# Two-layer adaptively modulated network with convolution, attention, retention and MLP blocks

A Trainium2 kernel in Tile, and a series of changes to it. Each change is traced through the code, then its result is given.

The kernel keeps the residual `res`, the parameters `par` and the modulation `mod` in SBUF, and runs an even layer (gated long convolution and attention), an odd layer (retention) and an MLP for each. Products with the streamed weights are three matmuls over high and low `F32R` parts (`mm3`), and the PSUM banks carry the tags `m`, `a`, `d` and `n`. Weights stream through five `raw` slots on the sync queue and are split by ScalarE and VectorE. The opening, `start`, runs in manual order: it sums squares for the first norm, forms the first modulation by `first_mm`, `first_copy`, `first_turn` and `first_mod`, and interleaves the first projection with the filter network. Waits between engines come from recorded reads and writes of tiles, and slot reuse from the release of a tile after its last access.

## The inputs

The reference program's inputs, by name, type and shape:

~~~text
x: float32 [1, 256, 1024]
c: float32 [1, 1024]
ctx: float32 [1, 256, 1024]
c_ctx: float32 [1024]
ada_w: float32 [2, 1024, 6144]
ada_b: float32 [2, 6144]
norm_mix_g: float32 [2, 1024]
norm_mlp_g: float32 [2, 1024]
mlp_w1: float32 [2, 1024, 4096]
mlp_w2: float32 [2, 4096, 1024]
ev_w_in: float32 [1, 1024, 2304]
ev_w_out: float32 [1, 1024, 1024]
hy_conv_w: float32 [1, 3, 1536]
hy_conv_b: float32 [1, 1536]
hy_w1: float32 [1, 33, 64]
hy_b1: float32 [1, 64]
hy_w2: float32 [1, 64, 64]
hy_b2: float32 [1, 64]
hy_w3: float32 [1, 64, 1024]
hy_freq: float32 [1, 64]
hy_decay: float32 [1, 2, 512]
hy_bias: float32 [1, 512]
attn_sink: float32 [1, 8]
od_w_in: float32 [1, 1024, 8192]
od_w_out: float32 [1, 2048, 1024]
ret_log_rate: float32 [1, 2, 4]
final_g: float32 [1024]
~~~

## The kernel

This version passes the check below. Parts that the changes do not touch are left out, as marked.

~~~python
import math
from contextlib import nullcontext
import numpy as np
import concourse.bass as bass
import concourse.tile as tile
from concourse import mybir
F32 = mybir.dt.float32
F32R = mybir.dt.float32r
BF16 = mybir.dt.bfloat16
AF = mybir.ActivationFunctionType
ALU = mybir.AluOpType
AX = mybir.AxisListType
P = 128
D = 1024
KT = 8
SEQ = 256
TOK = 512
D_FF = 4096
EPS = 1e-6
GRID_W = 64
HY = 512
NFREQ = 256
NEG = -1e30
TWO_PI = 2.0 * math.pi
MAGIC = 1.5 * 2.0**23
RET_HEADS = 4
MLP1_TAGS = ((("qh", "ql"), ("kh0", "kl0")), (("kh1", "kl1"), ("vh", "vl")))
PRIO = 400
NORM_PRIO = 700
START_PRIO = 2000
T2_MLP, T2_EVEN, T2_ODD = 8, 8, 6
EVEN_MORE = 1
ORDER = (0, 4, 1, 5, 2, 3)
SLOT0 = (2, 2, 2)
SLOTS = ((1, 1, 1, 1, 0, 2), (1, 1, 1, 1, 1, 1), (1, 1, 1, 1, 1, 1), (1, 1, 1, 2, 1, 1))
SPREAD2 = 2
SH_A, SC_A, G_A, SH_M, SC_M, G_M = range(6)
PAR = {}
# ... lines 39 to 46 left out
N_PAR = _n
CST = {}
# ... lines 49 to 52 left out
N_CST = _n
def unit_list():
    u = []
    def a(name, kts, c0):
        u.append((name, tuple(kts), tuple(range(c0, c0 + 128))))
    def b(name, cols, js=range(4)):
        for j in js:
            u.append((name, (2 * j, 2 * j + 1), tuple(cols)))
    def mlp(layer):
        def w1(g):
            if g == 0:
                b(f"w1_{layer}", range(512))
            for m in range(4 if g == 0 else 0, 8):
                a(f"w1_{layer}", range(8), g * 1024 + m * 128)
        def w2(g):
            for m in range(8):
                a(f"w2_{layer}", range(8 * g, 8 * g + 8), m * 128)
# ... lines 70 to 75 left out
    def qcols(t):
        return [*range(iq + 64 * t, iq + 64 * t + 64), *range(iq + 64 * (4 + t), iq + 64 * (4 + t) + 64)]
# ... lines 78 to 99 left out
def od_out_units(u, hd):
    for mp in range(4):
        u.append(("od_out", tuple(range(4 * hd, 4 * hd + 4)), tuple(range(256 * mp, 256 * mp + 256))))
class Build:
    def __init__(self, tc, I, out, dbg=None):
        self.tc, self.nc, self.I, self.out, self.dbg = tc, tc.nc, I, out, dbg
        nc = self.nc
        self.V, self.S, self.G, self.PE = nc.vector, nc.scalar, nc.gpsimd, nc.tensor
        self.queue, self.los = [], []
        self.engines = {mybir.EngineType.PE, mybir.EngineType.Activation, mybir.EngineType.DVE}
        self.n_units = len(unit_list())
        self.unit_made = 0
    def dump(self, name, ap):
        if self.dbg is not None and name in self.dbg:
            self.nc.sync.dma_start(self.dbg[name], ap)
    def mm(self, o, lhsT, rhs, start, stop):
        return self.PE.matmul(o, lhsT=lhsT, rhs=rhs, start=start, stop=stop)
    def mm3(self, o, lhs, rhs, first, last):
        (lh, ll), (rh, rl) = lhs, rhs
        self.mm(o, lh, rh, first, False)
        self.mm(o, lh, rl, False, False)
        self.last_mm = self.mm(o, ll, rh, False, last).ins
    def tt(self, o, a, b, op, eng=None):
        return (eng or self.V).tensor_tensor(o, a, b, op=op)
    def lo(self, o, x, hi, eng=None):
        return self.tt(o, x, hi.bitcast(F32), ALU.subtract, eng)
    def psm(self):
        return self.ps.tile([P, 512], F32, tag="m", name="psm", bufs=3)
    def psa(self):
        return self.ps.tile([P, 512], F32, tag="a", name="psa", bufs=3)
    def four(self):
        return [self.psm(), self.psm(), self.psm(), self.psa()]
    def psd(self):
        return self.ps.tile([P, 512], F32, tag="d", name="psd", bufs=1)
    def psn(self):
        return self.ps.tile([P, 512], F32, tag="n", name="psn", bufs=1)
    def t2(self, n=512):
        return self.tmp2.tile([P, n], F32, tag="t2", name="t2", bufs=self.n_t2)
    def nq(self):
        return self.tmp.tile([P, 512], F32, tag="nq", name="nq", bufs=4)
    def raw(self, src):
        t = self.wp.tile([P, 1024], F32, tag="raw", name="raw", bufs=5)
        self.last_dma = self.nc.sync.dma_start(t, src).ins
        return t
    def unit_raw(self):
        src = self.raw(self.I["w"][self.unit_made])
        self.unit_made += 1
        return src
    def make_unit(self, src=None):
        with self.tc.high_priority(PRIO):
            src = src or self.unit_raw()
            hi = self.wp.tile([P, 1024], F32R, tag="wh", name="wh", bufs=3)
            lo = self.wp.tile([P, 1024], F32R, tag="wl", name="wl", bufs=3)
            self.S.copy(hi, src)
            self.lo(lo, src, hi)
        return hi, lo
    def make_ahead(self):
        if self.unit_made < self.n_units:
            self.queue.append(self.make_unit())
    def unit(self, ahead=2):
        while len(self.queue) < ahead and self.unit_made < self.n_units:
            self.queue.append(self.make_unit())
        return self.queue.pop(0)
    def ada_mm(self, ps, kt, j, n, rhs):
        self.PE.matmul(
            ps[32 * j : 32 * j + 32, 0:n], lhsT=self.csil[:, kt, :], rhs=rhs,
            start=kt == 0, stop=kt == 7, tile_position=(0, 32 * j),
        )
    def ada_out(self, layer, ps, n, runs):
        sb = self.tmp.tile([P, n], F32, tag="ad", name="ad", bufs=1)
# ... lines 170 to 186 left out
    def first_mm(self, kt):
        ps = self.psd()
        for s in range(4):
            for j in range(4):
                c = 512 * (s % 2) + P * j
                self.PE.matmul(
                    ps[32 * j : 32 * j + 32, 0:P], lhsT=self.csil[:, s + 4 * (j // 2), :], rhs=self.first_in[kt][s // 2][c // 512][:, c % 512 : c % 512 + P],
                    start=s == 0, stop=s == 3, tile_position=(0, 32 * j),
                )
        return ps
    def first_copy(self, ps):
        sb = self.tmp.tile([P, P], F32, tag="ad", name="ad", bufs=1)
        self.S.copy(sb, ps[:, 0:P])
        return sb
    def first_turn(self, ps, sb):
        self.mm(ps[:, 0:4], sb, self.cst[:, CST["sel"][0] : CST["sel"][1]], True, True)
    def first_mod(self, ps, kt):
        m = self.mod[0][:, SH_A : SC_A + 1, kt]
        p0 = PAR["ada_b0"][0]
        bias = self.par[:, p0 : p0 + 16].rearrange("p (v k) -> p v k", v=2)[:, :, kt : kt + 1].to_broadcast([P, 2, 2])
        self.tt(m, ps[:, 0:4].rearrange("p (v i) -> p v i", v=2), bias, ALU.add)
        g0 = PAR["mix_g0"][0] + kt
        c = self.mod[0][:, SC_A, kt]
        self.V.tensor_scalar(c, c, 1.0, self.par[:, g0 : g0 + 1], op0=ALU.add, op1=ALU.mult)
# ... lines 211 to 222 left out
    def ada_rows(self, layer, vec, n):
        for kt in range(KT):
            src = self.raw(self.I["adat"][layer, vec, kt])
            for i in range(n):
                junk = self.tmp2.tile([P, 1024], F32, tag="ac", name="ac", bufs=2)
# ... lines 228 to 239 left out
    def more(self, n=1):
        for _ in range(n):
            while self.adas:
                try:
                    if next(self.adas[0]):
                        return
                    break
                except StopIteration:
                    self.adas.pop(0)
    def all_adas(self):
        while self.adas:
            self.more()
    def square(self, kt, g):
        sq = self.nq()
        self.S.activation(sq[:, g], self.res[:, kt, g], AF.Square)
        return sq
    def sums(self, T, n):
        acc = self.nq()
        g = slice(0, T)
        first = self.square(0, g)
        for kt in range(1, n):
            sq = self.square(kt, g)
            self.tt(acc[:, g], (first if kt == 1 else acc)[:, g], sq[:, g], ALU.add)
        return acc
    def rstd(self, acc, n, g, psr):
        rs = self.rstd_first(acc, n, g)
        self.across(rs, (g.stop - g.start) // P, psr[:, g], self.nq())
        return psr[:, g]
    def rstd_first(self, acc, n, g):
        return self.inv_sqrt(self.rstd_sums(self.rstd_parts(acc, n, g), g), (g.stop - g.start) // P, D)
    def rstd_parts(self, acc, n, g):
        for kt in range(n, KT - 1):
            sq = self.square(kt, g)
            self.tt(acc[:, g], acc[:, g], sq[:, g], ALU.add)
        return [acc] + ([self.square(KT - 1, g)] if n < KT else [])
    def rstd_sums(self, parts, g, ps=None):
        nt = (g.stop - g.start) // P
        ps = self.psa() if ps is None else ps
        for i, x in enumerate(parts):
            for t in range(nt):
                ts = slice(g.start + t * P, g.start + t * P + P)
                self.mm(ps[:, 2 * t : 2 * t + 2], x[:, ts], self.ones[:, 0:2], i == 0 and t == 0, i == len(parts) - 1 and t == nt - 1)
        return ps[:, 0 : 2 * nt].rearrange("p (t x) -> p t x", x=2)[:, :, 0]
    def across(self, rs, n, ps, dg):
        self.mm(ps, self.ones, self.diagonal(rs, n, dg), True, True)
    def diagonal(self, rs, n, dg):
        dg = dg[:, : n * P]
        self.tt(
            dg.rearrange("p (t j) -> p t j", t=n),
            self.ident.unsqueeze(1).to_broadcast([P, n, P]),
            rs.unsqueeze(2).to_broadcast([P, n, P]), ALU.mult,
        )
        return dg
    def inv_sqrt(self, x, n, count, eps=EPS):
        V = self.V
        v, r, a = (self.small.tile([P, 4], F32, tag=f"nw{i}", name="nw")[:, :n] for i in range(3))
        self.S.activation(r, x, AF.Sqrt, bias=self.eps if eps else 0.0, scale=1.0 / count)
        V.tensor_scalar(v, x, 1.0 / count, eps, op0=ALU.mult, op1=ALU.add)
        V.reciprocal(r, r)
        V.scalar_tensor_tensor(a, r, -0.5, r, op0=ALU.mult, op1=ALU.mult)
        self.tt(a, a, v, ALU.mult)
        V.scalar_tensor_tensor(r, a, 1.5, r, op0=ALU.add, op1=ALU.mult)
        return r
    def modulated(self, layer, sh, sc, psr, h, kts, g, new):
        mod = self.mod[layer]
        parts = []
        for kt in kts:
            t = new()
            for i in range(2):
                s = slice(max(g.start, SEQ * i), min(g.stop, SEQ * i + SEQ))
                if s.start < s.stop:
                    parts.append((kt, t, s, mod[:, sc, kt, i : i + 1], mod[:, sh, kt, i : i + 1]))
        for kt, t, s, a, b in parts:
            r = psr[:, s.start - g.start : s.stop - g.start]
            self.V.scalar_tensor_tensor(t[:, s], self.res[:, kt, s], a, r, op0=ALU.mult, op1=ALU.mult)
            self.last_act = self.S.activation(h[kt][0][:, s], t[:, s], AF.Identity, bias=b).ins
            self.los.append((h[kt], t, s, b))
            self.lows(2)
    def lows(self, lag=0):
        while len(self.los) > lag:
            h, t, s, b = self.los.pop(0)
            self.last_lo = self.V.scalar_tensor_tensor(h[1][:, s], t[:, s], b, h[0][:, s].bitcast(F32), op0=ALU.add, op1=ALU.subtract).ins
    def norm_late(self, layer, sh, sc, h, part):
        lat = slice(0, SEQ)
        mod = self.mod[layer]
        dg = self.nq()
        self.V.memset(dg[:, SEQ : SEQ + 2], 1.0 / P)
        for i, (hi, lo) in enumerate(self.h_whole):
# ... lines 328 to 337 left out
        with self.tc.manual_schedule(engines={mybir.EngineType.PE}):
# ... lines 339 to 346 left out
            self.rms = self.tmp2.tile([P, SEQ + 2], F32, tag="diff", name="rms", bufs=1)
            with self.tc.high_priority(NORM_PRIO):
                self.S.copy(self.rms, ps[:, : SEQ + 2])
    def norm_proj(self, layer, sh, sc, h, part):
        lat, ctx = slice(0, SEQ), slice(SEQ, TOK)
        acc, both, late = self.begun
        prio = lambda: self.tc.high_priority(NORM_PRIO)
        def mod(g, *kts, flush=False):
            with prio():
                self.modulated(layer, sh, sc, both if g is lat else other, h, kts, g, self.nq if flush else self.t2)
                if flush:
                    self.lows()
# ... lines 359 to 390 left out
    def split(self, pool, tag, src, n):
        hi = pool.tile([P, n], F32R, tag=tag, name="hi")
        lo = pool.tile([P, n], F32R, tag=tag, name="lo")
        self.S.copy(hi, src)
        self.lo(lo, src, hi)
        return hi, lo
    def add_res(self, ps, layer, vec, m, g):
        for i in range(2):
            s = slice(max(g.start, SEQ * i), min(g.stop, SEQ * i + SEQ))
            if s.start < s.stop:
                r = self.res[:, m, s]
                self.V.scalar_tensor_tensor(r, ps[:, s], self.mod[layer][:, vec, m, i : i + 1], r, op0=ALU.mult, op1=ALU.add)
# ... lines 403 to 418 left out
    def proj_k(self, h, pss, kts, first, last, u=None, x0=0, ms=range(4)):
        wh, wl = u or self.unit()
        for x, kt in enumerate(kts):
            for m in ms:
                c = (x + x0) * 512 + m * 128
                self.mm3(pss[m], (wh[:, c : c + 128], wl[:, c : c + 128]), h[kt], first and x == 0, last and x == len(kts) - 1)
    def proj_a(self, h, T, ps=None, u=None, g=None, kts=range(8), first=0, last=7):
        ps = self.psm() if ps is None else ps
        wh, wl = u or self.unit()
        g = g or slice(0, T)
        for kt in kts:
            c = kt * 128
            self.mm3(ps[:, g], (wh[:, c : c + 128], wl[:, c : c + 128]), (h[kt][0][:, g], h[kt][1][:, g]), kt == first, kt == last)
        return ps
# ... lines 433 to 459 left out
    def mlp(self, layer, T, spread=0, pool=None):
        tc = self.tc
        with nullcontext(pool) if pool else tc.tile_pool(name="mlp", bufs=1, reuse_waits="tile") as pool:
            if layer == 0:
                self.tmp2, self.n_t2 = pool, T2_MLP
                self.cond = pool.tile([P, 2, 1024], F32, tag="cond", name="cond")
                self.nc.sync.dma_start(self.cond, self.I["ccrow"])
            TW = T if layer == 0 else T + 2
# ... lines 468 to 480 left out
            def evac(g, m, ps):
                if m == 0:
                    tags = [("hh", "hl")] * 2 if layer == 0 else MLP1_TAGS[g % 2]
                    hid[g] = [[pool.tile([P, 4 * T], F32R, tag=x, name="hid", bufs=1 if layer else 4) for x in pair] for pair in tags]
# ... lines 485 to 493 left out
                def rest():
                    if layer:
                        self.S.activation(q[:, :T], q[:, :T], AF.Relu, bias=q[:, T : T + 1])
                        self.S.activation(q[:, :T], q[:, :T], AF.Square)
                    self.S.copy(hh[:, sl], q[:, :T])
                    self.lo(hl[:, sl], q[:, :T], hh[:, sl])
# ... lines 500 to 530 left out
    def h_tiles(self, pool, T):
        h = []
        self.h_whole = []
        for i in range(2):
            hh = pool.tile([P, 4 * T], F32R, tag=f"hx{i}", name="hx")
            hl = pool.tile([P, 4 * T], F32R, tag=f"hy{i}", name="hy")
            self.h_whole.append((hh, hl))
            h += [(hh[:, j * T : j * T + T], hl[:, j * T : j * T + T]) for j in range(4)]
        return h
    def sine(self, o, ps, par):
        V = self.V
        fr, b = par
        a = self.nq()[:, :P]
        k = self.nq()[:, :P]
        V.tensor_scalar(a, ps, b, fr, op0=ALU.add, op1=ALU.mult)
        yield
        V.tensor_scalar(k, a, 1.0 / TWO_PI, MAGIC, op0=ALU.mult, op1=ALU.add)
        yield
        V.tensor_scalar(k, k, MAGIC, None, op0=ALU.subtract)
        yield
        c1 = 6.28125
        c2 = float(np.float32(np.round((TWO_PI - c1) * 2**21) / 2**21))
        c3 = float(np.float32(TWO_PI - c1 - c2))
        for c in (c1, c2, c3):
            V.scalar_tensor_tensor(a, k, -c, a, op0=ALU.mult, op1=ALU.add)
            yield
        lim = 3.1415925
        V.tensor_scalar(a, a, lim, -lim, op0=ALU.min, op1=ALU.max)
        self.S.activation(o, a, AF.Sin)
    def start_loads(self, pool):
        nc, I = self.nc, self.I
        self.hp = pool.tile([P, 256], F32, tag="c2", name="hyp")
        nc.scalar.dma_start(self.hp, I["hyp"])
        nc.scalar.dma_start(self.cst, I["cst"])
        self.first_in = {}
        self.first_w = []
        def ada0(kt, tiles):
            parts = []
            for i, t in enumerate(tiles):
                n = t.shape[-1]
                c, o = divmod(i * n, 1024)
                self.last_load = nc.sync.dma_start(t, I["ada0"][kt, c, :, o : o + n]).ins
                parts += [t[:, 512 * j : 512 * j + 512] for j in range(n // 512)]
            self.first_in[kt] = parts[:2], parts[2:]
        def raw(n):
            return [self.wp.tile([P, 1024], F32, tag="raw", name="raw", bufs=5) for _ in range(n)]
        def unit(halves=False):
            t = raw(1)[0]
            for x in range(2 if halves else 1):
                g = slice(512 * x, 512 * x + 512) if halves else slice(0, 1024)
                nc.sync.dma_start(t[:, g], I["w"][self.unit_made, :, g])
                if x == 0 and halves:
                    yield
            self.unit_made += 1
            self.first_w.append(t)
            yield
        whole = lambda *tags: [pool.tile([P, 1024], F32, tag=x, name="ada0") for x in tags]
        ada0(0, raw(2))
        u = unit(True)
        next(u)
        ada0(1, raw(2))
        next(u)
        ada0(2, whole("hr", "hi"))
        self.hid = pool.tile([P, 256], F32, tag="c2", name="hid")
        yield
        next(unit())
        x0 = pool.tile([P, 2, 1024], F32, tag="x0", name="ada0")
        ada0(3, [x0[:, 0], x0[:, 1]])
        self.row = pool.tile([P, 1536], F32, tag="pt", name="row")
        ada0(4, whole("pt", "pt"))
        next(unit())
        self.w3 = pool.tile([P, 1024], F32, tag="pt", name="w3")
        nc.sync.dma_start(self.row, I["hyrow"])
        nc.sync.dma_start(self.w3, I["w3"])
        for kt in (5, 6):
            ada0(kt, [pool.tile([P, 512], F32, tag="c2", name="ada0") for _ in range(4)])
        yield
        next(unit())
        ada0(7, raw(2))
        yield
    def start(self, pool, h, loads):
        tc, nc, V, S, G = self.tc, self.nc, self.V, self.S, self.G
        next(loads)
        hp = self.hp
        lat, ctx = slice(0, SEQ), slice(SEQ, TOK)
        everything = slice(0, TOK)
        engines = {mybir.EngineType.PE, mybir.EngineType.Activation, mybir.EngineType.DVE, mybir.EngineType.SP}
        b1, b2, fr = (self.par[:, PAR["hy"][0] + i : PAR["hy"][0] + i + 1] for i in range(3))
        t0 = CST["tneg"][0]
        dexp = pool.tile([P, 2, 2, 512], F32, tag="zt", name="dexp")
        ht = self.ht = pool.tile([P, 2, 2, 512], F32, tag="zt", name="ht")
        hid = self.hid
        half = [slice(64 * t, 64 * t + 64) for t in range(2)]
        ws = {}
        def steps(g, n=99):
            for _ in range(n):
                next(g, 0)
        with tc.manual_schedule(engines=engines):
            sq = {}
            def square(kt):
                sq[kt] = self.t2()
                S.activation(sq[kt], self.res[:, kt], AF.Square)
            def add(a, b):
                self.tt(sq[a], sq[a], sq.pop(b), ALU.add)
            def table(f):
                S.activation(self.small.tile([P, 4], F32, tag="pre", name="pre")[:, 0:1], self.eps, f)
            def weights_hi(kt):
                j, x = kt // 2, kt % 2
                if x == 0:
                    ws[j] = [self.wp.tile([P, 1024], F32R, tag=t, name=n, bufs=3) for t, n in (("wh", "hi"), ("wl", "lo"))]
                c = slice(512 * x, 512 * x + 512)
                S.copy(ws[j][0][:, c], self.first_w[j][:, c])
            def weights_lo(kt):
                j, x = kt // 2, kt % 2
                c = slice(512 * x, 512 * x + 512)
                self.lo(ws[j][1][:, c], self.first_w[j][:, c], ws[j][0][:, c])
            def layer(lhs, rhs):
                ps = self.psm()
                for t in range(2):
                    self.PE.matmul(ps[half[t], :P], lhsT=lhs[half[t]], rhs=rhs[half[t]], start=True, stop=True, tile_position=(64 * t, 64 * t))
                return ps
            table(AF.Silu)
            pm = layer(hp[:, 0:64], hp[:, 64:192])
            sine = self.sine(hid[:, 0:P], pm[:, :P], (fr, b1))
            steps(sine)
            c0 = PAR["cc"][0]
            S.activation(self.csil[:, :, 0:2], self.par[:, c0 : c0 + 16].rearrange("p (k i) -> p k i", i=2), AF.Silu)
            square(0)
            pm = layer(hp[:, 192:256], hid[:, 0:P])
            square(1)
            add(0, 1)
            sine = self.sine(hid[:, P : 2 * P], pm[:, :P], (fr, b2))
            steps(sine, 6)
            square(2)
            square(3)
            steps(sine)
            add(2, 3)
            square(4)
            add(0, 2)
            square(5)
            add(4, 5)
            square(6)
            add(0, 4)
            square(7)
            table(AF.Sqrt)
            sums = self.rstd_sums([sq[6], sq[0], sq[7]], everything, self.psa())
            ps = self.first_mm(0)
            next(loads)
            w3, row = self.w3, self.row
            rs = self.inv_sqrt(sums, 4, D)
            sb = self.first_copy(ps)
            weights_hi(0)
            psr = self.psn()
            dg = self.t2()
            for t, g in enumerate((lat, ctx)):
                self.diagonal(rs[:, 2 * t : 2 * t + 2], 2, dg[:, g])
                if t == 0:
                    self.first_turn(ps, sb)
                self.mm(psr[:, g], self.ones, dg[:, g], True, True)
            self.first_mod(ps, 0)
            def begin(kt, g=None):
                self.modulated(0, SH_A, SC_A, psr, h, (kt,), everything, self.nq)
            begin(0)
            weights_lo(0)
            self.lows()
            ps = self.first_mm(1)
            sb = self.first_copy(ps)
            weights_hi(1)
            pss = self.four()
            def product(kt, a, b):
                w, x = ws[kt // 2], h[kt]
                for m in range(4):
                    c = (kt % 2) * 512 + m * P
                    self.mm(pss[m], w[a][:, c : c + P], x[b], kt == 0 and a == 0 and b == 0, kt == 7 and b == 1)
            def hts(i):
                psh = [self.psa(), self.psa()]
                for t in range(2):
                    self.PE.matmul(psh[t], lhsT=hid[half[t], P : 2 * P], rhs=w3[half[t], 512 * i : 512 * i + 512], start=True, stop=True, tile_position=(64 * t, 0))
                for t in range(2):
                    self.tt(ht[:, t, i], psh[t], dexp[:, t, i], ALU.mult)
            acc = None
            for kt in range(8):
                if kt == 0:
                    product(kt, 0, 0)
                    self.first_turn(ps, sb)
                    self.first_mod(ps, 1)
                    weights_lo(1)
                    next(loads)
                if kt < 7:
                    begin(kt + 1)
                    self.lows()
                if kt:
                    product(kt, 0, 0)
                product(kt, 1, 0)
                if kt < 6:
                    ps = self.first_mm(kt + 2)
                    sb = self.first_copy(ps)
                    weights_hi(kt + 2)
                    weights_lo(kt + 2)
                product(kt, 0, 1)
                if kt < 6:
                    self.first_turn(ps, sb)
                    self.first_mod(ps, kt + 2)
                if kt == 3:
                    table(AF.Exp)
                    S.activation(row[:, 0:1024], row[:, 0:1024], AF.Abs)
                if kt in (4, 5):
                    t = kt - 4
                    for i in range(2):
                        S.activation(dexp[:, t, i], row[:, 512 * i : 512 * i + 512], AF.Exp, scale=self.cst[:, t0 + t : t0 + t + 1])
                if kt in (5, 6):
                    i = kt - 5
# ... lines 743 to 745 left out
                    for t in range(2):
                        x = self.t2()
                        S.activation(x, ht[:, t, i], AF.Square)
                        if acc is None:
                            acc = x
                        else:
# ... lines 752 to 754 left out
    def filter_norm(self, pool):
        nc, V, S, G = self.nc, self.V, self.S, self.G
        ht = self.ht
        rs = self.inv_sqrt(self.rstd_sums([self.ht_sums], slice(0, 512), self.psd()), 4, 1, 0.0)
        yield 1
        rn = self.nq()
        psr = self.psd()
# ... lines 762 to 764 left out
        eo = pool.tile([P, 2, 2, 512], F32, tag="zt", name="eo")
# ... lines 766 to 768 left out
    def filter(self, pool):
# ... lines 770 to 773 left out
        self.hr = pool.tile([P, 2, 512], F32, tag="hr", name="hr")
        self.hi = pool.tile([P, 2, 512], F32, tag="hi", name="hi")
        self.hn = pool.tile([P, 512], F32, tag="hn", name="hn")
        def spec(o, tab, which, ft, real):
            ps = self.psm()
            for t in range(2):
                self.mm(ps, dft[:, tab, t, ft * 128 : ft * 128 + 128], eo[:, which, t], t == 0, t == 1)
            a = self.t2()
            self.tt(a, ps, rn, ALU.mult)
            if real:
                self.tt(a, a, bias, ALU.add)
            S.activation(o, a, AF.Copy, scale=self.cst[:, w0 + ft : w0 + ft + 1])
# ... lines 786 to 797 left out
    def conv(self, ps, idx, u=None):
        w0, b0 = PAR["conv_w"][0], PAR["conv_b"][0]
        w = [self.par[:, w0 + 12 * j + idx : w0 + 12 * j + idx + 1] for j in range(3)]
        u = self.t2() if u is None else u
        self.S.activation(u, ps, AF.Identity, scale=w[1], bias=self.par[:, b0 + idx : b0 + idx + 1])
        pv = ps.rearrange("p (g t) -> p g t", g=2)
        uv = u.rearrange("p (g t) -> p g t", g=2)
        self.V.scalar_tensor_tensor(uv[:, :, 1:], pv[:, :, :-1], w[0], uv[:, :, 1:], op0=ALU.mult, op1=ALU.add)
        self.V.scalar_tensor_tensor(uv[:, :, :-1], pv[:, :, 1:], w[2], uv[:, :, :-1], op0=ALU.mult, op1=ALU.add)
        return u
    def rope2d(self, ps, pool):
        return self.rope2d_of(self.rope2d_in(ps), pool)
    def rope2d_in(self, ps):
        x = self.t2()
        self.S.copy(x, ps)
        return x
    def rope2d_of(self, x, pool):
        sw = self.t2()
        lat = x[:, :SEQ]
        self.V.stream_shuffle(sw[:, :SEQ], lat, mask=[(i + 16) % 32 for i in range(32)])
        self.tt(sw[:, :SEQ], sw[:, :SEQ], self.rope[:, 1], ALU.mult)
        self.tt(lat, lat, self.rope[:, 0], ALU.mult)
        self.tt(lat, lat, sw[:, :SEQ], ALU.add)
        return self.split(pool, "c2", x, 512)
    def even(self):
        tc, nc, V, S, G, I = self.tc, self.nc, self.V, self.S, self.G, self.I
        with tc.tile_pool(name="even", bufs=1, reuse_waits="tile") as pool0:
            class Sized:
                bufs = {"c2": 10, "zt": 2, "x0": 1, "y": 4, "pt": 4}
                def tile(self, shape, dt, tag, name):
                    return pool0.tile(shape, dt, tag=tag, name=name, bufs=self.bufs.get(tag, 1))
            pool = Sized()
            self.tmp2, self.n_t2 = pool0, T2_EVEN
            self.rope = pool.tile([P, 2, SEQ], F32, tag="rope", name="rope")
            self.mask = pool.tile([P, 2, P], BF16, tag="mask", name="mask")
            self.identb = pool.tile([P, P], BF16, tag="identb", name="identb")
            hy = [pool.tile([P, 2048], F32R, tag="y", name="hy") for _ in range(4)]
            cols = lambda kt: slice((kt % 4) * 512, (kt % 4) * 512 + 512)
            h = [(hy[2 * (kt // 4)][:, cols(kt)], hy[2 * (kt // 4) + 1][:, cols(kt)]) for kt in range(8)]
            everything = slice(0, TOK)
            loads = self.start_loads(pool)
            pss = self.start(pool, h, loads)
            self.first_prio.close()
            with tc.issue_after(self.last_load):
                self.dft_raw = pool.tile([P, 2, 2, 256], F32, tag="x0", name="dftraw")
                nc.sync.dma_start(self.dft_raw, I["dft"])
                nc.sync.dma_start(self.rope, I["rope2"])
                mask_f = self.t2(256)
                nc.sync.dma_start(mask_f, I["mask2"])
            V.tensor_copy(self.mask, mask_f.rearrange("p (a b) -> p a b", a=2))
            V.tensor_copy(self.identb, self.ident)
            pk, pv, pq0, pq1 = pss
            q = [None] * 4
            self.qs = q
            zt, x1, x0, cat = [], {}, None, [None] * 8
            Y, tabs, pss = {}, [], []
            table = lambda n: [x[:, P * n : P * n + P] for x in tabs]
            vz = pool.tile([P, 4, P], F32, tag="v", name="v")
            later = []
            def turn(i, z):
                if not zt:
                    zt.extend(pool.tile([P, 4, 512], F32R, tag="zt", name="zt") for _ in range(2))
                pz = self.psm()
                for t in range(4):
                    self.PE.transpose(pz[:, t * P : t * P + P], z[:, t * P : t * P + P], self.ident)
                pz3 = pz.rearrange("p (t c) -> p t c", t=4)
                cs = slice(P * i, P * i + P)
                S.copy(zt[0][:, :, cs], pz3)
                self.lo(zt[1][:, :, cs], pz3, zt[0][:, :, cs])
            def item(n):
                nonlocal x0
                ps, u = self.psm(), self.unit()
                self.proj_a(h, TOK, ps, u, kts=range(4))
                yield
                self.proj_a(h, TOK, ps, u, kts=range(4, 8))
                before, later[:] = later[:], []
# ... lines 874 to 885 left out
                else:
                    if x0 is None:
                        x0 = pool.tile([P, 4, 512], F32, tag="x0", name="x0")
# ... lines 889 to 894 left out
            with tc.manual_schedule(engines={mybir.EngineType.PE}):
# ... lines 896 to 914 left out
                def halves():
                    for n in range(2, 14):
                        yield from item(n)
                        if n == 2:
                            yield from self.filter(pool)
                def spectrum(g, ft):
                    if ft == 0:
                        Y[g] = [pool.tile([P, 2, 2, 512], F32R, tag="y", name="y") for _ in range(2)]
# ... lines 923 to 938 left out
                def spectra():
                    raw = self.raw(I["dft2"])
                    tabs.extend(pool.tile([P, 1024], F32R, tag="pt", name="dft") for _ in range(2))
# ... lines 942 to 946 left out
                    for x in ORDER:
                        if x < 4:
                            spectrum(x // 2, x % 2)
                        else:
                            u = u or self.unit()
                            self.proj_k(cat, pss, (x,), x == 4, False, u, x - 4)
                        yield
                def fills():
                    yield from halves()
                    yield from spectra()
                fill = fills()
                def slot(n=1):
                    for _ in range(n):
                        next(fill, 0)
                for x in range(3):
                    heads[0][0][x]()
# ... lines 963 to 972 left out
                    heads[n][2]()
                for _ in range(99):
                    slot()
            S.activation(self.small.tile([P, 4], F32, tag="pre", name="pre"), self.last_sm, AF.Sqrt)
            y = {}
            def back(g):
                ab = [self.psa(), self.psa()]
                for x, ps in enumerate(ab):
                    for ft in range(2):
                        ri = (x + ft) % 2
                        self.mm3(ps, table(4 + 2 * ft + ri), (Y[g][0][:, ft, ri], Y[g][1][:, ft, ri]), ft == 0, ft == 1)
                y[g], b = [self.t2(), self.t2()], self.t2()
                S.copy(b, ab[1])
                for o, op in zip(y[g], (ALU.add, ALU.subtract)):
                    self.tt(o, ab[0], b, op)
            back(0)
            self.proj_k(cat, pss, (6, 7), False, False)
            back(1)
            ch = pool.tile([P, 4, 512], F32R, tag="zt", name="ch")
            cl = pool.tile([P, 4, 512], F32R, tag="zt", name="cl")
            for ct in range(4):
                ps = self.psa()
                for g in range(2):
                    for x in range(2):
                        o = (2 * g + x) * P
                        self.PE.transpose(ps[:, o : o + P], y[g][x][:, ct * P : ct * P + P], self.ident)
                u = self.t2()
                ps4 = ps.rearrange("p (g x t) -> p g x t", g=2, x=2)
                u4, x4 = (v.rearrange("p (g x t) -> p g x t", g=2, x=2) for v in (u, x0[:, ct]))
# ... lines 1002 to 1016 left out
    def attention(self, pool, t, k, vz, cat):
        V, S = self.V, self.S
        half = [slice(64 * u, 64 * u + 64) for u in range(2)]
        e = [[], []]
        st = [[self.small.tile([P, 4], F32, tag=f"at{i}", name="at", bufs=4) for i in range(4)] for _ in range(2)]
# ... lines 1022 to 1064 left out
        def turn(x):
            if not turned:
                turned.extend(pool.tile([P, 6, SEQ], F32, tag="pt", name="pt") for _ in range(2))
# ... lines 1068 to 1082 left out
        def values():
            ps = self.psn()
            for keys, n, cols in ((range(4), 4, slice(0, SEQ)), (range(2, 4), 2, slice(SEQ, 512))):
                for i, kt in enumerate(keys):
                    for u in range(2):
                        self.PE.matmul(
                            ps[half[u], cols], lhsT=vz[:, kt, half[u]], rhs=turned[u][:, kt if n == 4 else kt + 2],
                            start=i == 0, stop=i == n - 1, tile_position=(0, 64 * u),
                        )
            cat[4 + t] = self.split(pool, "c2", ps, 512)
        return [lambda x=x: scores(x) for x in range(3)], [lambda x=x: turn(x) for x in range(3)], values
    def odd(self, stop=False):
        tc, nc, V, S, G, I = self.tc, self.nc, self.V, self.S, self.G, self.I
        with tc.tile_pool(name="odd", bufs=1, reuse_waits="tile") as pool:
            self.tmp2, self.n_t2 = pool, T2_ODD
            h = self.h_tiles(pool, TOK)
            rope = pool.tile([P, 6, SEQ], F32, tag="rope", name="rope1")
            nc.sync.dma_start(rope, I["rope1"])
            diff = pool.tile([P, 2, 512], F32, tag="diff", name="diff")
            nc.sync.dma_start(diff, I["diff"])
            tri = pool.tile([P, 2, P], F32, tag="tri", name="tri")
            nc.sync.dma_start(tri, I["tri"])
            lg = pool.tile([P, 8], F32, tag="lg", name="lg")
# ... lines 1106 to 1122 left out
            def heads_qk(hd):
# ... lines 1124 to 1131 left out
                qh = pool.tile([P, 2, 2, SEQ], F32R, tag="qh", name="qh")
                ql = pool.tile([P, 2, 2, SEQ], F32R, tag="ql", name="ql")
                k = [
                    (pool.tile([P, 2, TOK], F32R, tag=f"kh{d}", name="kh"), pool.tile([P, 2, TOK], F32R, tag=f"kl{d}", name="kl"))
# ... lines 1136 to 1138 left out
                def put(hi, lo, x):
                    S.copy(hi, x)
                    self.lo(lo, x, hi)
# ... lines 1142 to 1154 left out
            def values():
# ... lines 1156 to 1164 left out
                vh = pool.tile([P, 4, 512], F32R, tag="vh", name="vh")
                vl = pool.tile([P, 4, 512], F32R, tag="vl", name="vl")
# ... lines 1167 to 1170 left out
            def scores(hd, q, k):
                out = []
                for d in range(2):
                    E = self.t2()
# ... lines 1175 to 1182 left out
                    sh = pool.tile([P, 896], F32R, tag=f"sh{d}", name="sh")
                    sl = pool.tile([P, 896], F32R, tag=f"sl{d}", name="sl")
# ... lines 1185 to 1199 left out
            def gates():
                sg = pool.tile([P, 2, 2, 512], F32, tag="sg", name="sg")
# ... lines 1202 to 1218 left out
            def outs(s, v, sg):
                for t in range(2):
                    ss = self.small.tile([P, 4], F32, tag="ss", name="ss")[:, :2]
# ... lines 1222 to 1234 left out
            def yt(sg):
                yh = pool.tile([P, 4, SEQ], F32R, tag="yh", name="yth", bufs=2)
                yl = pool.tile([P, 4, SEQ], F32R, tag="yl", name="ytl", bufs=2)
# ... lines 1238 to 1296 left out
    def run(self, stop=None):
        tc, nc, V, S, G, I = self.tc, self.nc, self.V, self.S, self.G, self.I
        from contextlib import ExitStack
        with ExitStack() as es:
            self.keep = es.enter_context(tc.tile_pool(name="keep", bufs=1))
            self.small = es.enter_context(tc.tile_pool(name="small", bufs=2))
            self.tmp = es.enter_context(tc.tile_pool(name="tmp", bufs=1))
            self.wp = es.enter_context(tc.tile_pool(name="wp", bufs=3))
            self.ps = es.enter_context(tc.tile_pool(name="ps", bufs=4, space=bass.MemoryType.PSUM))
# ... lines 1306 to 1308 left out
            self.par = keep.tile([P, N_PAR], F32, tag="par", name="par")
            self.cst = keep.tile([P, N_CST], F32, tag="cst", name="cst")
            self.res = keep.tile([P, KT, TOK], F32, tag="res", name="res")
            for k0, k1 in ((0, 2), (2, 4), (4, 6), (6, 7), (7, 8)):
                nc.sync.dma_start(self.res[:, k0:k1], I["x"][:, k0:k1])
            nc.scalar.dma_start(self.par, I["par"])
            self.ident = self.cst[:, CST["ident"][0] : CST["ident"][1]]
            self.ones = keep.tile([P, P], F32, tag="ones", name="ones")
            V.memset(self.ones, 1.0)
            self.eps = keep.tile([P, 1], F32, tag="eps", name="eps")
            V.memset(self.eps, EPS)
            self.csil = keep.tile([P, KT, 32], F32, tag="csil", name="csil")
            V.memset(self.csil, 0.0)
            self.nsink = keep.tile([P, 8], F32, tag="nsink", name="nsink")
            s0 = PAR["sink"][0]
            V.tensor_scalar(self.nsink, self.par[:, s0 : s0 + 8], -1.0, None, op0=ALU.mult)
            self.mod = [keep.tile([P, 6, KT, 2], F32, tag=f"mod{i}", name="mod") for i in range(2)]
            G.memset(self.mod[1], 0.0)
            self.even()
# ... lines 1328 to 1337 left out
    def final(self, hs):
        lat = slice(0, SEQ)
        f0 = PAR["fin_g"][0]
        banks = [[self.psa(), self.psa()], [self.psa(), self.psn()]]
        scaled = {}
        sums = self.psd()
        def product(m):
            ps = self.proj_a(hs, SEQ)
            with self.tc.high_priority(NORM_PRIO):
                self.add_res(ps, 1, G_M, m, lat)
        def scale(m):
            with self.tc.high_priority(NORM_PRIO):
                scaled[m] = self.t2(SEQ)
                g = self.par[:, f0 + m : f0 + m + 1]
                if m < 7:
                    self.S.activation(scaled[m], self.res[:, m, lat], AF.Copy, scale=g)
                else:
                    self.V.tensor_scalar(scaled[m], self.res[:, m, lat], g, None, op0=ALU.mult)
        def turn(m):
            for t in range(2):
                c = (m % 4) * P
                self.PE.transpose(banks[t][m // 4][:, c : c + P], scaled[m][:, t * P : t * P + P], self.ident)
# ... lines 1360 to 1377 left out
        with self.tc.high_priority(NORM_PRIO):
            rs = self.inv_sqrt(sums, 2, D)
            for t in range(2):
                y = self.wp.tile([P, 1024], F32, tag="raw", name="y", bufs=5)
# ... lines 1382 to 1439 left out
def arrange(a):
    f = {}
    def feat(v):
        return np.asarray(v).reshape(-1, P).T
# ... lines 1444 to 1448 left out
    f["ccrow"] = np.tile(np.stack([a["c"][0], a["c_ctx"]])[None], (P, 1, 1))
# ... lines 1450 to 1452 left out
    def put(name, v):
        par[:, PAR[name][0] : PAR[name][1]] = v
# ... lines 1455 to 1462 left out
    put("sink", np.tile(a["attn_sink"], (P, 1)))
    put("rate", np.tile(a["ret_log_rate"][0].reshape(1, 8), (P, 1)))
    par[:, PAR["hy"][0] : PAR["hy"][1]] = np.tile(np.stack([a["hy_b1"][0], a["hy_b2"][0], a["hy_freq"][0]], 1), (2, 1))
# ... lines 1466 to 1472 left out
    f["w3"] = np.tile(a["hy_w3"][0], (2, 1))
    f["hyrow"] = np.tile(np.concatenate([a["hy_decay"][0].reshape(-1), a["hy_bias"][0].reshape(-1)])[None], (P, 1))
# ... lines 1475 to 1495 left out
def kernel(**inputs):
# ... lines 1497 to 1500 left out
    I = {
        n: nc.dram_tensor(f"in_{n}", v.shape, mybir.dt.from_np(v.dtype), kind="ExternalInput").ap()
        for n, v in arrays.items()
    }
    out = nc.dram_tensor("out", (2, P, D), F32, kind="ExternalOutput").ap()
# ... lines 1506 to 1510 left out
~~~

## The check

Each version is built for the chip and then run in the instruction-level simulator with its race detector on. The run must end, and the outputs must be finite and agree with the reference within bounds. A version can fail by a data race (a PSUM bank conflict among them), a semaphore race, a deadlock, NaN or inf, wrong values, a read of memory that it has not written, or a refusal by the build. The simulator fills memory that was never written with NaN and refuses most reads of bytes that still belong to an earlier tile. Tile gives a tile its slot at its first write; tiles of one tag take their slots in the order in which the code first writes them, while other ready work may be reordered; a deadlock over slots is found when the kernel is built.

## Change 1, to the kernel above

~~~diff
--- before.py
+++ after.py
@@ -292,12 +292,14 @@
         return dg
     def inv_sqrt(self, x, n, count, eps=EPS):
         V = self.V
-        v, r, a = (self.small.tile([P, 4], F32, tag=f"nw{i}", name="nw")[:, :n] for i in range(3))
-        self.S.activation(r, x, AF.Sqrt, bias=self.eps if eps else 0.0, scale=1.0 / count)
-        V.tensor_scalar(v, x, 1.0 / count, eps, op0=ALU.mult, op1=ALU.add)
-        V.reciprocal(r, r)
-        V.scalar_tensor_tensor(a, r, -0.5, r, op0=ALU.mult, op1=ALU.mult)
-        self.tt(a, a, v, ALU.mult)
+        r, a = (self.small.tile([P, 4], F32, tag=f"nw{i}", name="nw")[:, :n] for i in range(2))
+        if eps:
+            self.S.activation(r, x, AF.Abs_reciprocal_sqrt, bias=self.eps, scale=1.0 / count)
+        else:
+            self.S.activation(r, x, AF.Sqrt, bias=0.0, scale=1.0 / count)
+            V.reciprocal(r, r)
+        V.scalar_tensor_tensor(a, r, -0.5 / count, r, op0=ALU.mult, op1=ALU.mult)
+        V.scalar_tensor_tensor(a, x, count * eps, a, op0=ALU.add, op1=ALU.mult)
         V.scalar_tensor_tensor(r, a, 1.5, r, op0=ALU.add, op1=ALU.mult)
         return r
     def modulated(self, layer, sh, sc, psr, h, kts, g, new):
@@ -560,8 +562,8 @@
     def start_loads(self, pool):
         nc, I = self.nc, self.I
         self.hp = pool.tile([P, 256], F32, tag="c2", name="hyp")
-        nc.scalar.dma_start(self.hp, I["hyp"])
-        nc.scalar.dma_start(self.cst, I["cst"])
+        nc.sync.dma_start(self.hp, I["hyp"])
+        nc.sync.dma_start(self.cst, I["cst"])
         self.first_in = {}
         self.first_w = []
         def ada0(kt, tiles):
@@ -645,49 +647,50 @@
                 c = slice(512 * x, 512 * x + 512)
                 self.lo(ws[j][1][:, c], self.first_w[j][:, c], ws[j][0][:, c])
             def layer(lhs, rhs):
-                ps = self.psm()
+                ps = self.psa()
                 for t in range(2):
                     self.PE.matmul(ps[half[t], :P], lhsT=lhs[half[t]], rhs=rhs[half[t]], start=True, stop=True, tile_position=(64 * t, 64 * t))
                 return ps
             table(AF.Silu)
-            pm = layer(hp[:, 0:64], hp[:, 64:192])
-            sine = self.sine(hid[:, 0:P], pm[:, :P], (fr, b1))
-            steps(sine)
+            g0 = self.par[:, PAR["mix_g0"][0] : PAR["mix_g0"][1]]
+            V.tensor_scalar(g0, g0, -0.5 / D, None, op0=ALU.mult)
+            sums = self.psn()
+            square(0)
+            square(1)
+            add(0, 1)
+            square(2)
+            square(3)
             c0 = PAR["cc"][0]
             S.activation(self.csil[:, :, 0:2], self.par[:, c0 : c0 + 16].rearrange("p (k i) -> p k i", i=2), AF.Silu)
-            square(0)
-            pm = layer(hp[:, 192:256], hid[:, 0:P])
-            square(1)
-            add(0, 1)
-            sine = self.sine(hid[:, P : 2 * P], pm[:, :P], (fr, b2))
-            steps(sine, 6)
-            square(2)
-            square(3)
-            steps(sine)
+            self.mm(sums, self.ones, sq[0], True, False)
             add(2, 3)
             square(4)
-            add(0, 2)
             square(5)
+            pm = layer(hp[:, 0:64], hp[:, 64:192])
+            self.mm(sums, self.ones, sq[2], False, False)
             add(4, 5)
             square(6)
-            add(0, 4)
             square(7)
-            table(AF.Sqrt)
-            sums = self.rstd_sums([sq[6], sq[0], sq[7]], everything, self.psa())
+            self.mm(sums, self.ones, sq[4], False, False)
+            add(6, 7)
+            self.mm(sums, self.ones, sq[6], False, True)
+            table(AF.Abs_reciprocal_sqrt)
+            sine = self.sine(hid[:, 0:P], pm[:, :P], (fr, b1))
+            steps(sine, 6)
             ps = self.first_mm(0)
             next(loads)
             w3, row = self.w3, self.row
-            rs = self.inv_sqrt(sums, 4, D)
-            sb = self.first_copy(ps)
+            psr, r0, q = self.t2(), self.t2(), self.t2()
+            for g in (lat, ctx):
+                S.activation(r0[:, g], sums[:, g], AF.Abs_reciprocal_sqrt, bias=self.eps, scale=1.0 / D)
+                S.activation(q[:, g], r0[:, g], AF.Square)
+                V.scalar_tensor_tensor(q[:, g], sums[:, g], D * EPS, q[:, g], op0=ALU.add, op1=ALU.mult)
+                V.scalar_tensor_tensor(psr[:, g], q[:, g], -3.0 * D, r0[:, g], op0=ALU.add, op1=ALU.mult)
+                if g is lat:
+                    sb = self.first_copy(ps)
+                    self.first_turn(ps, sb)
+            self.first_mod(ps, 0)
             weights_hi(0)
-            psr = self.psn()
-            dg = self.t2()
-            for t, g in enumerate((lat, ctx)):
-                self.diagonal(rs[:, 2 * t : 2 * t + 2], 2, dg[:, g])
-                if t == 0:
-                    self.first_turn(ps, sb)
-                self.mm(psr[:, g], self.ones, dg[:, g], True, True)
-            self.first_mod(ps, 0)
             def begin(kt, g=None):
                 self.modulated(0, SH_A, SC_A, psr, h, (kt,), everything, self.nq)
             begin(0)
@@ -697,6 +700,8 @@
             sb = self.first_copy(ps)
             weights_hi(1)
             pss = self.four()
+            table(AF.Sin)
+            steps(sine)
             def product(kt, a, b):
                 w, x = ws[kt // 2], h[kt]
                 for m in range(4):
@@ -727,6 +732,10 @@
                     sb = self.first_copy(ps)
                     weights_hi(kt + 2)
                     weights_lo(kt + 2)
+                if kt == 0:
+                    pm = layer(hp[:, 192:256], hid[:, 0:P])
+                if kt == 1:
+                    steps(self.sine(hid[:, P : 2 * P], pm[:, :P], (fr, b2)))
                 product(kt, 0, 1)
                 if kt < 6:
                     self.first_turn(ps, sb)
@@ -973,7 +982,7 @@
                     heads[n][2]()
                 for _ in range(99):
                     slot()
-            S.activation(self.small.tile([P, 4], F32, tag="pre", name="pre"), self.last_sm, AF.Sqrt)
+            S.activation(self.small.tile([P, 4], F32, tag="pre", name="pre"), self.last_sm, AF.Abs_reciprocal_sqrt)
             y = {}
             def back(g):
                 ab = [self.psa(), self.psa()]
~~~

This change computes the normalisation with `Abs_reciprocal_sqrt`, sums squares in one `psn` bank, keeps `psr` in SBUF, moves two loads to the sync queue and reorders the sine work. Two things are to be checked: whether the -0.5 / D multiplied into `g0` exactly cancels the factor left in `psr` for every reader of `mix_g0`, and whether the reordered `psa`, `nq` and `t2` tiles always find free slots.

`q` is (sums + D * EPS) * r0², and `psr` is (q - 3.0 * D) * r0. One Newton step on v = sums / D + EPS is r0 * (1.5 - 0.5 * v * r0²). Since q = D * v * r0², `psr` times -0.5 / D is that step. D is 1024, so the factor is a power of two and rounds nothing. In the printed lines the reader of `mix_g0` is `first_mod`, which reads `self.par[:, g0 : g0 + 1]` for `kt` 0 to 7, behind the scaling in DVE order, and `begin` hands the same `psr` to all eight `modulated` calls, where `a` and `r` multiply.

The `a` tiles are `pm`, the last bank of `four()` and the second `pm`: three for `bufs=3`. `hts`, which needs the `dexp` of `kt` 4 and 5, reuses the two `pm` banks, each already read by its first sine step. Of four `nq` slots, the open sine and `begin(0)` use three. Eight squares fill the eight `t2` slots, and the `add` calls and `sums` matmuls consume them before `r0`, `q` and `psr` are written. `hid` now takes its `c2` slot after the eight `ada0` tiles of `kt` 5 and 6, but `first_mm(0)`, which frees two `raw` slots for the two unit loads ahead of them, no longer stands behind a reader of `hid`.

Verdict: it passes the check.

Result: the version passed the check.

## Change 2, on top of change 1

~~~diff
--- before.py
+++ after.py
@@ -651,30 +651,37 @@
                 for t in range(2):
                     self.PE.matmul(ps[half[t], :P], lhsT=lhs[half[t]], rhs=rhs[half[t]], start=True, stop=True, tile_position=(64 * t, 64 * t))
                 return ps
+            idle = self.psa()
+            def fill(n):
+                for _ in range(n):
+                    self.mm(idle[:, 0:P], self.ones, self.ones, True, True)
             table(AF.Silu)
-            g0 = self.par[:, PAR["mix_g0"][0] : PAR["mix_g0"][1]]
-            V.tensor_scalar(g0, g0, -0.5 / D, None, op0=ALU.mult)
+            fill(12)
             sums = self.psn()
             square(0)
             square(1)
             add(0, 1)
             square(2)
             square(3)
-            c0 = PAR["cc"][0]
-            S.activation(self.csil[:, :, 0:2], self.par[:, c0 : c0 + 16].rearrange("p (k i) -> p k i", i=2), AF.Silu)
             self.mm(sums, self.ones, sq[0], True, False)
+            fill(3)
             add(2, 3)
             square(4)
             square(5)
+            self.mm(sums, self.ones, sq[2], False, False)
             pm = layer(hp[:, 0:64], hp[:, 64:192])
-            self.mm(sums, self.ones, sq[2], False, False)
+            fill(1)
             add(4, 5)
             square(6)
             square(7)
             self.mm(sums, self.ones, sq[4], False, False)
             add(6, 7)
             self.mm(sums, self.ones, sq[6], False, True)
+            c0 = PAR["cc"][0]
+            S.activation(self.csil[:, :, 0:2], self.par[:, c0 : c0 + 16].rearrange("p (k i) -> p k i", i=2), AF.Silu)
             table(AF.Abs_reciprocal_sqrt)
+            g0 = self.par[:, PAR["mix_g0"][0] : PAR["mix_g0"][1]]
+            V.tensor_scalar(g0, g0, -0.5 / D, None, op0=ALU.mult)
             sine = self.sine(hid[:, 0:P], pm[:, :P], (fr, b1))
             steps(sine, 6)
             ps = self.first_mm(0)
@@ -683,20 +690,23 @@
             psr, r0, q = self.t2(), self.t2(), self.t2()
             for g in (lat, ctx):
                 S.activation(r0[:, g], sums[:, g], AF.Abs_reciprocal_sqrt, bias=self.eps, scale=1.0 / D)
+                if g is ctx:
+                    sb = self.first_copy(ps)
+                    fill(2)
+                    self.first_turn(ps, sb)
                 S.activation(q[:, g], r0[:, g], AF.Square)
                 V.scalar_tensor_tensor(q[:, g], sums[:, g], D * EPS, q[:, g], op0=ALU.add, op1=ALU.mult)
                 V.scalar_tensor_tensor(psr[:, g], q[:, g], -3.0 * D, r0[:, g], op0=ALU.add, op1=ALU.mult)
-                if g is lat:
-                    sb = self.first_copy(ps)
-                    self.first_turn(ps, sb)
             self.first_mod(ps, 0)
             weights_hi(0)
+            fill(4)
             def begin(kt, g=None):
                 self.modulated(0, SH_A, SC_A, psr, h, (kt,), everything, self.nq)
             begin(0)
             weights_lo(0)
             self.lows()
             ps = self.first_mm(1)
+            fill(5)
             sb = self.first_copy(ps)
             weights_hi(1)
             pss = self.four()
@@ -855,6 +865,8 @@
                 nc.sync.dma_start(mask_f, I["mask2"])
             V.tensor_copy(self.mask, mask_f.rearrange("p (a b) -> p a b", a=2))
             V.tensor_copy(self.identb, self.ident)
+            s0 = PAR["sink"][0]
+            V.tensor_scalar(self.nsink, self.par[:, s0 : s0 + 8], -1.0, None, op0=ALU.mult)
             pk, pv, pq0, pq1 = pss
             q = [None] * 4
             self.qs = q
~~~

This change adds filler matmuls into an `idle` bank, reorders the `csil`, `g0`, `layer` and `first_turn` work, and writes `nsink` again in `even`. Two things are to be checked: whether `idle`, `pm` and the bank taken by `four()` fit the three `psa` slots in manual order, and whether `csil` and the scaled `g0` are written before `first_mm` and `first_mod` read them.

`fill(12)` first writes `idle`, `layer(hp[:, 0:64], hp[:, 64:192])` writes `pm`, and `four()` takes three `m` banks and one `a` bank. That is three `a` tiles for `bufs=3`. The next one is the second `layer` at `kt == 0`. PE has then passed `fill(5)`, the last access of `idle`, and `pm` was read by the first sine step, so the slot depends only on earlier instructions. The fillers write a bank of their own, so the accumulation in `sums`, of tag `n`, is untouched.

The `AF.Silu` activation of `csil` is written after the last `sums` matmul and before `ps = self.first_mm(0)`; the recorded read makes PE wait for it. The scaling of `g0` stands ahead of `first_mod(ps, 0)` in DVE order. In the `ctx` pass `first_copy` precedes `first_turn`, and `first_mod` follows the loop. The `nsink` line in `even` negates the same `sink` columns as the one in `run`, so both writes agree.

Verdict: it passes the check.

Result: the version passed the check.

## Change 3, on top of change 2

~~~diff
--- before.py
+++ after.py
@@ -1332,7 +1332,7 @@
             self.res = keep.tile([P, KT, TOK], F32, tag="res", name="res")
             for k0, k1 in ((0, 2), (2, 4), (4, 6), (6, 7), (7, 8)):
                 nc.sync.dma_start(self.res[:, k0:k1], I["x"][:, k0:k1])
-            nc.scalar.dma_start(self.par, I["par"])
+            nc.sync.dma_start(self.par, I["par"])
             self.ident = self.cst[:, CST["ident"][0] : CST["ident"][1]]
             self.ones = keep.tile([P, P], F32, tag="ones", name="ones")
             V.memset(self.ones, 1.0)
@@ -1341,8 +1341,6 @@
             self.csil = keep.tile([P, KT, 32], F32, tag="csil", name="csil")
             V.memset(self.csil, 0.0)
             self.nsink = keep.tile([P, 8], F32, tag="nsink", name="nsink")
-            s0 = PAR["sink"][0]
-            V.tensor_scalar(self.nsink, self.par[:, s0 : s0 + 8], -1.0, None, op0=ALU.mult)
             self.mod = [keep.tile([P, 6, KT, 2], F32, tag=f"mod{i}", name="mod") for i in range(2)]
             G.memset(self.mod[1], 0.0)
             self.even()
~~~

This change moves the `par` load from the scalar queue to the sync queue and drops the `nsink` computation in `run`, leaving the one in `even`. Two things are to be checked: whether every reader of `par`, including the in-place `g0` scaling, is ordered after the load on its new queue, and whether the remaining `nsink` write precedes every read of `nsink`.

On the sync queue the `par` load follows five loads into `res`, and all six fill tiles of the `keep` pool, so none waits for a slot. The manual SP order in `start` concerns only the later parts of `start_loads`. The readers in `start` are recorded after the load, first the `csil` activation on ScalarE, then `V.tensor_scalar(g0, g0, -0.5 / D, None, op0=ALU.mult)` on VectorE. The in-place scaling both reads and overwrites what the DMA wrote, so it waits for the completion of that DMA. Each `first_mod` is recorded behind the scaling on the same engine and sees the scaled columns.

`self.nsink` is still allocated in `run`, but it takes its slot at its first write, which is the line in `even` after `V.tensor_copy(self.identb, self.ident)`. That line reads eight `sink` columns of `par`. The attention steps called at `heads[0][0][x]()` come in the PE block further down, so the write of the eight negated sink columns is recorded before attention.

Verdict: it passes the check.

Result: the version passed the check.

## Change 4, to the kernel above

~~~diff
--- before.py
+++ after.py
@@ -591,8 +591,6 @@
         ada0(1, raw(2))
         next(u)
         ada0(2, whole("hr", "hi"))
-        self.hid = pool.tile([P, 256], F32, tag="c2", name="hid")
-        yield
         next(unit())
         x0 = pool.tile([P, 2, 1024], F32, tag="x0", name="ada0")
         ada0(3, [x0[:, 0], x0[:, 1]])
@@ -602,24 +600,22 @@
         self.w3 = pool.tile([P, 1024], F32, tag="pt", name="w3")
         nc.sync.dma_start(self.row, I["hyrow"])
         nc.sync.dma_start(self.w3, I["w3"])
+        self.hid = pool.tile([P, 256], F32, tag="c2", name="hid")
         for kt in (5, 6):
             ada0(kt, [pool.tile([P, 512], F32, tag="c2", name="ada0") for _ in range(4)])
-        yield
-        next(unit())
+            if kt == 5:
+                next(unit())
         ada0(7, raw(2))
-        yield
-    def start(self, pool, h, loads):
+    def start(self, pool, h):
         tc, nc, V, S, G = self.tc, self.nc, self.V, self.S, self.G
-        next(loads)
-        hp = self.hp
+        hp, hid, w3, row = self.hp, self.hid, self.w3, self.row
         lat, ctx = slice(0, SEQ), slice(SEQ, TOK)
         everything = slice(0, TOK)
-        engines = {mybir.EngineType.PE, mybir.EngineType.Activation, mybir.EngineType.DVE, mybir.EngineType.SP}
+        engines = {mybir.EngineType.PE, mybir.EngineType.Activation, mybir.EngineType.DVE}
         b1, b2, fr = (self.par[:, PAR["hy"][0] + i : PAR["hy"][0] + i + 1] for i in range(3))
         t0 = CST["tneg"][0]
         dexp = pool.tile([P, 2, 2, 512], F32, tag="zt", name="dexp")
         ht = self.ht = pool.tile([P, 2, 2, 512], F32, tag="zt", name="ht")
-        hid = self.hid
         half = [slice(64 * t, 64 * t + 64) for t in range(2)]
         ws = {}
         def steps(g, n=99):
@@ -675,8 +671,6 @@
             table(AF.Sqrt)
             sums = self.rstd_sums([sq[6], sq[0], sq[7]], everything, self.psa())
             ps = self.first_mm(0)
-            next(loads)
-            w3, row = self.w3, self.row
             rs = self.inv_sqrt(sums, 4, D)
             sb = self.first_copy(ps)
             weights_hi(0)
@@ -715,7 +709,6 @@
                     self.first_turn(ps, sb)
                     self.first_mod(ps, 1)
                     weights_lo(1)
-                    next(loads)
                 if kt < 7:
                     begin(kt + 1)
                     self.lows()
@@ -835,8 +828,9 @@
             cols = lambda kt: slice((kt % 4) * 512, (kt % 4) * 512 + 512)
             h = [(hy[2 * (kt // 4)][:, cols(kt)], hy[2 * (kt // 4) + 1][:, cols(kt)]) for kt in range(8)]
             everything = slice(0, TOK)
-            loads = self.start_loads(pool)
-            pss = self.start(pool, h, loads)
+            with tc.manual_schedule(engines={mybir.EngineType.SP}):
+                self.start_loads(pool)
+            pss = self.start(pool, h)
             self.first_prio.close()
             with tc.issue_after(self.last_load):
                 self.dft_raw = pool.tile([P, 2, 2, 256], F32, tag="x0", name="dftraw")
~~~

This change makes `start_loads` a plain function run under an SP-only manual schedule before `start`, and allocates `hid` later. Two things are to be checked: whether the `raw` loads beyond five slots can wait in SP order for readers that appear only in `start` without a cycle, and whether `hp`, `hid` and the `ada0` tiles fit the `c2` slots in first-write order.

`start_loads` first asks for five `raw` tiles: two in `ada0(0, raw(2))`, one in `unit(True)`, two in `ada0(1, raw(2))`. That is all of `bufs=5`. The sixth belongs to the `next(unit())` after `ada0(2, whole("hr", "hi"))`, and its DMA keeps its place in SP order. The first slots to come back are those read by `first_mm(0)`, which on PE stands behind `layer(hp[:, 192:256], hid[:, 0:P])`.

That `layer` reads `hid`, whose first write is the `AF.Sin` activation in `start`. The `c2` slots suffice in number: `hp`, eight `ada0` tiles and `hid` make ten of ten. The order is what binds. The eight loads for `kt` 5 and 6 are now written in the code before `hid`, so `hid` takes its slot after theirs.

On SP those eight loads stand behind the sixth `raw` load. So that load waits for `first_mm(0)`, `first_mm(0)` for `hid`, `hid` for the eight `c2` loads, and they for the sixth `raw` load. With five of five `raw` slots held, the circle is closed.

Verdict: it deadlocks.

Result: the version deadlocked.

~~~text
DeadlockException: Deadlock detected!
Tile raw_120 (needed by I-121, InstDMACopy from kernel.py::581) is waiting for a slot of tag 'raw' (without tag= or offset=, a tile's tag is its name) of pool 'wp' (bufs=5); all of that tag's slots are held by raw_105, raw_106, raw_109, raw_111, raw_112.
If the tiles on a line above must be live at the same time, raise bufs= for their tag or give some of them another tag.
  line 1500, in kernel: with tile.TileContext(nc, schedule_with_timeline_sim=True) as tc:
~~~

## Change 5, on top of change 1

~~~diff
--- before.py
+++ after.py
@@ -651,9 +651,12 @@
                 for t in range(2):
                     self.PE.matmul(ps[half[t], :P], lhsT=lhs[half[t]], rhs=rhs[half[t]], start=True, stop=True, tile_position=(64 * t, 64 * t))
                 return ps
+            idle = self.psa()
+            def fill(n):
+                for _ in range(n):
+                    self.mm(idle[:, 0:P], self.ones, self.ones, True, True)
             table(AF.Silu)
-            g0 = self.par[:, PAR["mix_g0"][0] : PAR["mix_g0"][1]]
-            V.tensor_scalar(g0, g0, -0.5 / D, None, op0=ALU.mult)
+            fill(12)
             sums = self.psn()
             square(0)
             square(1)
~~~

This change adds an `idle` bank with twelve filler matmuls and removes the in-place scaling of `g0` by -0.5 / D. Two things are to be checked: whether `idle` leaves enough `psa` slots for `pm` and the later `psa` tiles, and whether the gain built by `first_mod` times `psr` still equals the intended normalised scale.

`idle` is written only by `fill(12)`, at the head of PE order. `pm` and the last bank of `four()` take the other two of three `a` slots. The second `layer` then finds the slot of `idle` or of the first `pm` released, since both were last accessed by earlier instructions. The banks suffice.

`psr` is still (q - 3.0 * D) * r0 with q = (sums + D * EPS) * r0². With r0 close to 1 / sqrt(sums / D + EPS), q is close to D, so `psr` is close to -2 * D * r0, which is -2048 * r0. The deleted lines put the factor -0.5 / D = -1 / 2048 into `g0`. Now `first_mod` forms (c + 1.0) times the plain `mix_g0` column.

In `modulated`, t = res * a * r is therefore about -2048 times the normalised value, for all eight `kt` and both halves, while the shift `b` is added unscaled. `product` multiplies this `h` by the weights into the banks returned as `pk`, `pv`, `pq0` and `pq1`. Every projection of the first layer is wrong, though finite.

Verdict: it gives wrong values.

Result: the version gave wrong values.

~~~text
output 0 (1, 256, 1024): relative error 1.483e+00 (under 2e-2 is asked for); farthest at (0, 131, 695): 277.0577392578125 for -11.208375930786133
~~~
